# A change to a kernel

A Trainium2 kernel in Tile. Each change is traced through the code before it is run; then its result is given, and at the end why.

## The inputs

From the reference program:

~~~python
D_MODEL = 1024
BATCH = 1
SEQ = 256
DEPTH = 1
MEM_LEN = 256
D_CONV = D_MODEL
CONV_KERNEL = 31
D_SHORT = D_MODEL
SHORT_KERNEL = 3
D_POOL = D_MODEL
POOL_WINDOWS = (2, 4, 8, 16)
N_POOL_GROUPS = 4
POOL_GROUP = D_POOL // N_POOL_GROUPS
N_BRANCHES = 3
D_IN_PROJ = 2 * D_CONV + 3 * D_SHORT + D_POOL + N_BRANCHES * D_MODEL
N_XHEADS = 4
XHEAD_DIM = D_MODEL // N_XHEADS
N_EXPERTS = 32
TOP_K = 4
D_EXPERT = D_MODEL
SWIGLU_LIMIT = 7.0
SWIGLU_ALPHA = 1.702
EXPERT_BLOCK = 128
DEEPNORM_ALPHA = float((2 * DEPTH) ** 0.25)
DEEPNORM_BETA = float((8 * DEPTH) ** -0.25)
LN_EPS = 1e-5
DEPTH_2 = 2
HEAD_DIM = 64
N_SB_HEADS = 8
N_MOBA_HEADS = 8
N_ATT_HEADS = N_SB_HEADS + N_MOBA_HEADS
ATT_W = N_ATT_HEADS * HEAD_DIM
SB_QBLOCK = 128
MOBA_BLOCK = 256
MOBA_TOPK = 3
MOBA_QBLOCK = 32
N_RET_HEADS = 4
RET_DK = D_MODEL // N_RET_HEADS
RET_DV = 2 * RET_DK
RET_QK_W = N_RET_HEADS * RET_DK
RET_V_W = N_RET_HEADS * RET_DV
RET_CHUNK = 128
D_FF = -(-8 * D_MODEL // 768) * 256
def setup_inputs(seed=0):
    out = dict(first_inputs(seed))
    for name, value in second_inputs(seed + 1).items():
        if name != "x":
            out[name + "_2"] = value
    return out
def setup_inputs(seed=0):
    import zlib
    import numpy as np
    out = dict(_drawn_inputs(seed))
    spreads = {}
    factors = {'mem_ln_g': 4.962,
     'mem_ln_b': 2.891,
     'ln_a_b': 4.214,
     'b_a_out': 3.791,
     'b_gu': 8.0,
     'b_down': 8.0,
     'ret_gn_2': 2.883}
    for name, (base, spread) in spreads.items():
        noise = np.random.default_rng([zlib.crc32(name.encode()), seed]).standard_normal(out[name].shape)
        drawn = base * np.exp(spread * noise) if base else spread * noise
        out[name] = __import__('jax').numpy.asarray(drawn.astype(out[name].dtype))
    for name, factor in factors.items():
        out[name] = (out[name] * factor).astype(out[name].dtype)
    return out
~~~

## The kernel

This version passes the check below. Parts that the changes do not touch are left out, as marked.

~~~python
import math
from collections import deque
from contextlib import ExitStack
import numpy as np
import concourse.bass as bass
import concourse.tile as tile
from concourse import mybir
from concourse._compat import with_exitstack
F32 = mybir.dt.float32
F32R = mybir.dt.float32r
I32 = mybir.dt.int32
AF = mybir.ActivationFunctionType
# ... lines 13 to 15 left out
D = 1024
T = 256
NCH = 8
NE = 32
CAP = 64
DFF = 2816
NFF = DFF // 128
# ... lines 23 to 29 stand in the diff
QP = ()
HB = 3
PJ = (2, 2, 2, 3, 4, 4)
FIRST = 0
QKV = [('k', 0), ('q', 0), ('v', 0), ('k', 1), ('q', 1), ('v', 1)]
NB = 3
TP = 7
UTAP = 4
AHD = (0, 0, 0, 2)
AZ = 4
LAG = ((1, 1), (1, 1))
# ... lines 41 to 60 stand in the diff
    ("mem_ln_g", 8), ("mem_ln_b", 8), ("b_in", 72), ("conv_a_w", 31 * 8), ("conv_a_b", 8),
    ("ln_a_g", 8), ("ln_a_b", 8), ("b_a_out", 8), ("conv_b_w", 24), ("pool_scale", 8),
    ("ln1_g", 8), ("ln1_b", 8), ("ln2_g", 8), ("ln2_b", 8), ("ln3_g", 8), ("ln3_b", 8),
    ("ada_b_2", 96), ("norm_gains_2", 32), ("ret_gn_2", 16), ("final_norm_2", 8), ("c_2", 8),
# ... lines 65 to 74 left out
def _pack(slices):
    n = len(slices)
    while len(slices) % 16:
        slices.append(slices[-1])
# ... lines 79 to 90 left out
def host_layout(inp):
    A = {k: np.asarray(v) for k, v in inp.items()}
# ... lines 93 to 98 left out
    for n, w in VECS:
        v = A[n]
        if n == "conv_a_w":
# ... lines 102 to 109 left out
    sec = {"a1": 0, "a2": 1, "gb": 2, "gc": 3, "v": 4, "pool": 5, "ga": 6, "gb_": 7, "gc_": 8}
    def wi(s, j):
        return _slices(win, slice(sec[s] * 1024 + j * 256, sec[s] * 1024 + j * 256 + 256))
    sl = []
# ... lines 114 to 122 stand in the diff
        sl += wi("gc_", j)
    for j in range(4):
        sl += wi("gb_", j) + _slices(A["w_b_out"][0], _blk(j))
    for j in range(4):
        sl += wi("ga", j)
    for n, js in (("w_xk", (0, 4)), ("w_xv", (0, 4)), ("w_a_out", (0, 4)), ("w_mix_out", (0, 4)), ("w_xq", (0, 4)), ("w_xo", (0, 4))):
        for j in range(*js):
            sl += _slices(A[n][0], _blk(j))
    r["wpre"], _ = _pack(sl)
    ada = A["ada_w_2"].transpose(1, 0, 2).reshape(1024, 12288)
    r["wadb"] = np.ascontiguousarray(ada.T.reshape(24, 4, 128, 1024).transpose(0, 2, 1, 3))
    r["cb"] = np.ascontiguousarray(np.broadcast_to(A["c_2"], (128, 1024)))
# ... lines 135 to 137 left out
    sl = []
    for n, half in QKV:
        for j in range(2):
            sl += _slices({"k": wk, "q": wq, "v": wv}[n], _blk(2 * half + j))
    for rows in ((slice(512, 1024), slice(0, 512)) if FIRST else (slice(0, 512), slice(512, 1024))):
        for j in range(4):
            sl += _slices(A["att_w_o_2"][0][rows], _blk(j))
# ... lines 145 to 152 left out
    sl += ffn(0)
    ri = A["ret_w_in_2"][0]
    for h in range(4):
        for j in range(2):
            sl += _slices(ri, _blk(16 + 2 * h + j))
        sl += _slices(ri, _blk(h)) + _slices(ri, _blk(4 + h))
        for j in range(2):
            sl += _slices(ri, _blk(8 + 2 * h + j))
    for rows in (slice(0, 1536), slice(1536, 2048)):
        for j in range(4):
            sl += _slices(A["ret_w_o_2"][0][rows], _blk(j))
    sl += ffn(1)
    r["wpost"], _ = _pack(sl)
    r["rw"] = np.ascontiguousarray(A["router_w"][0].reshape(8, 128, NE).transpose(1, 0, 2))
    r["rb"] = np.ascontiguousarray(np.broadcast_to(A["router_b"][0][None], (128, NE)))
    r["wgu"] = np.ascontiguousarray(A["w_gu"][0].reshape(NE // 2, 2, NCH, 128, 2 * D).transpose(0, 2, 3, 1, 4))
# ... lines 169 to 180 left out
    cst.append(np.broadcast_to(ci.reshape(1, 64), (128, 64)))
# ... lines 182 to 193 left out
    caus = np.where(k[:, None] >= q[None, :], 0.0, NEG)
# ... lines 195 to 199 left out
    for h in range(4):
        lg = np.log1p(-(2.0 ** (-5.0 - h)))
        d = q[None, :] - k[:, None]
        d0 = np.where(d >= 0, np.exp(lg * np.maximum(d, 0)), 0.0)
# ... lines 204 to 207 left out
INS = ["xT", "memT", "cols", "wpre", "wadb", "cb", "wpost", "rw", "rb", "wgu", "wdn", "bgu", "bdn", "cst", "cst2", "cst3", "cst4", "dec"]
class Weights:
    GR = 4
    def __init__(self, B, dram, share):
        self.B, self.dram, self.share = B, dram, share
        self.i = self.j = 0
        self.ready = deque()
        self.ins = ()
# ... lines 216 to 219 left out
    def load(self, g, parts=None):
        if parts is None and (g in self.raw or g >= self.dram.shape[0]):
# ... lines 222 to 228 left out
    def split(self, eng=None):
        g, s = divmod(self.j, 16)
        self.load(g)
        nc = self.B.nc
        src = self.raw[g][:, s:s + self.GR, :]
        if self.aside and self.j // self.GR in self.aside:
            eng = nc.gpsimd
        if self.j in self.place:
            wh, wl = self.place.pop(self.j)
        else:
            wh = self.B.wp.tile([128, self.GR, 256], F32R, tag="wh", name="wh")
            wl = self.B.wp.tile([128, self.GR, 256], F32R, tag="wl", name="wl")
        self.ins = (nc.scalar.activation(wh, src, AF.Copy).ins,
                    (eng or nc.vector).tensor_tensor(wl, src, wh.bitcast(F32), op=ALU.subtract).ins)
        self.ready.append((wh, wl))
        self.j += self.GR
        if s + self.GR == 16:
            del self.raw[g]
    def prefetch(self, n, eng=None):
        while self.j < self.i + n * self.GR:
            self.split(eng)
    def next(self):
        k = self.i % self.GR
        if k == 0:
            if self.i == self.j:
                self.split()
            self.cur = self.ready.popleft()
        self.i += 1
        return self.cur[0][:, k, :], self.cur[1][:, k, :]
# ... lines 258 to 260 left out
def program(ctx: ExitStack, tc: tile.TileContext, A, out, stop=None):
# ... lines 262 to 265 left out
    V, S, G, PE = nc.vector, nc.scalar, nc.gpsimd, nc.tensor
    cp = ctx.enter_context(tc.tile_pool(name="cp", bufs=1))
    B.raw = ctx.enter_context(tc.tile_pool(name="raw", bufs=RB))
    tp = ctx.enter_context(tc.tile_pool(name="tp", bufs=TP))
    ps = ctx.enter_context(tc.tile_pool(name="ps", bufs=4, space=PSUM))
    def tmp(shape=(128, 256), tag="t", dt=F32, bufs=None):
        return tp.tile(list(shape), dt, tag=tag, name="tmp_" + tag, bufs=bufs)
    def psum(shape, tag="mm", bufs=None):
        return ps.tile(list(shape), F32, tag=tag, name="ps_" + tag, bufs=bufs)
    X0 = cp.tile([128, NCH, T], F32, name="X0")
# ... lines 276 to 291 left out
    def col(name, c, w=1):
        return cols[:, COL[name] + c:COL[name] + c + w]
    S.activation(tmp((128, 1), tag="junk", bufs=2), eps5, AF.Sigmoid)
# ... lines 295 to 299 left out
    bg = deque()
    def paced():
        es = ExitStack()
        for i in (*wst.ins, *also):
            es.enter_context(tc.issue_after(i))
        return es
# ... lines 306 to 313 left out
    spare = [lambda: None]
    class Part:
        def __init__(self, st, XH, XL, width):
            self.st, self.XH, self.XL, self.width = st, XH, XL, width
            self.pts = [psum([128, width]) for _ in range(2)]
            self.k = 0
        def run(self, n):
            for k in range(self.k, self.k + n):
                wh, wl = self.st.next()
# ... lines 323 to 328 left out
    def product(st, XH, XL, kcs, evac, taps=0, width=T, mid={}, rest=None, ahead=0):
        spare[0]()
        pts = [psum([128, width]) for _ in range(2)]
        n = len(kcs)
        with ExitStack() as es:
            for i, kc in enumerate(kcs):
                wh, wl = st.next()
                if i in mid:
                    es.enter_context(tc.issue_after(mid[i]()))
# ... lines 338 to 349 left out
        if rest is None:
            out()
        else:
            rest.append(out)
        pump(taps % 2)
    def product_tok(st, XH, XL, kcs, evac, taps=0):
        spare[0]()
        pts = [psum([128, 256]) for _ in range(2)]
        n = len(kcs)
        for i, kc in enumerate(kcs):
            wh, wl = st.next()
# ... lines 361 to 373 left out
    def columns(H, L, *vs):
        for k, v in enumerate(vs):
            split(H[:, :, T + k], L[:, :, T + k], v)
    def scaled(H, L, c, x, g):
        i = S.activation(H[:, c, :T], x, AF.Copy, scale=g)
        V.scalar_tensor_tensor(L[:, c, :T], x, g, H[:, c, :T].bitcast(F32), op0=ALU.mult, op1=ALU.subtract)
        return i.ins
# ... lines 381 to 384 left out
    def split(dst_h, dst_l, src):
        return (S.activation(dst_h, src, AF.Copy).ins,
                V.tensor_tensor(dst_l, src, dst_h.bitcast(F32), op=ALU.subtract).ins)
    def behind(*ins):
        es = ExitStack()
        for i in ins:
            es.enter_context(tc.issue_after(i))
        return es
    def spread(dst, v, E):
        for t in range(2):
            d = tmp((128, 128))
            if E is S:
                i = S.activation(d, ident, AF.Copy, scale=v[:, t:t + 1])
            else:
                i = E.tensor_scalar(d, ident, v[:, t:t + 1], None, op0=ALU.mult)
            j = PE.matmul(dst[:, t * 128:t * 128 + 128], ones, d, start=True, stop=True)
        return j.ins
    class Stat:
        def __init__(self, center):
            self.center = center
            self.n = 0
            self.ins = None
            self.t = tp.tile([128, 2, T], F32, tag="stat", name="stat", bufs=2)
            self.late = []
        def add(self, r):
            n = self.n
            self.n += 1
            sq = self.t[:, 0, :]
            q = sq if n == 0 else tmp(tag="sq", bufs=2) if n > 5 else tmp()
            self.ins = S.activation(q, r, AF.Square).ins
            if n > 5:
                self.late.append((q, r))
            elif n == 0:
                if self.center:
                    G.tensor_copy(self.t[:, 1, :], r)
            else:
                if self.center:
                    G.tensor_tensor(self.t[:, 1, :], self.t[:, 1, :], r, op=ALU.add)
                G.tensor_tensor(sq, sq, q, op=ALU.add)
        def finish(self, eps, bank=False):
            self.sums()
            self.roots(eps, bank)
            return self.nm
        def sums(self):
            with behind(self.ins):
                S.activation(tmp((128, 1), tag="junk", bufs=2), eps5, AF.Sqrt)
            self.e = e = psum([128, 2, 2], tag="st", bufs=2)
            for i in range(1 + self.center):
                for t in range(2):
                    w = slice(128 * t, 128 * t + 128)
                    xs = [self.t[:, i, w]] + [x[i][:, w] for x in self.late]
                    for n, x in enumerate(xs):
                        i_ = PE.matmul(e[:, i, t:t + 1], x, mean[:, 0:1], start=(n == 0), stop=(n == 2))
            return i_.ins
        def roots(self, eps, bank=False):
            e = self.e
            rs = tmp((128, 2), tag="rs", bufs=2)
            mu = None
            if self.center:
                nm, m2 = tmp((128, 2), tag="nm", bufs=2), tmp((128, 2), tag="m2", bufs=2)
                V.tensor_scalar(nm, e[:, 1], -1.0, None, op0=ALU.mult)
                V.tensor_tensor(m2, nm, nm, op=ALU.mult)
                V.tensor_tensor(rs, e[:, 0], m2, op=ALU.subtract)
                S.activation(rs, rs, AF.Sqrt, bias=eps)
                if bank:
                    both = psum([128, 2, T], tag="st", bufs=2)
                    mu = both[:, 0]
                    spread(mu, nm, S)
                else:
                    b = psum([128, T], tag="st", bufs=2)
                    spread(b, nm, V)
                    mu = tmp(tag="mu", bufs=1)
                    S.activation(mu, b, AF.Copy)
            else:
                S.activation(rs, e[:, 0], AF.Sqrt, bias=eps)
            V.reciprocal(rs, rs)
            b = both[:, 1] if bank else psum([128, T], tag="st", bufs=2)
            i_ = spread(b, rs, S)
            self.nm = mu, b
            return i_
    line = []
    def normal(src, dst, H, L, c, nm, g, b, func=None, bank=False):
        mu, rs = nm
        x = src[:, c, :]
        if c == 0:
            line.clear()
# ... lines 471 to 477 stand in the diff
            y = psum([128, T], tag="tp", bufs=2)
            S.activation(y, t, func, bias=b)
            line.append(split(H[:, c, :], L[:, c, :], y)[1])
            return
        if H is not None:
            S.activation(H[:, c, :], t, AF.Identity, bias=b)
            line.append(V.scalar_tensor_tensor(L[:, c, :], t, b, H[:, c, :].bitcast(F32), op0=ALU.add, op1=ALU.subtract).ins)
        if dst is not None:
            if H is None and c % 2:
                S.activation(dst[:, c, :], t, AF.Identity, bias=b)
            else:
                G.tensor_scalar(dst[:, c, :], t, b, None, op0=ALU.add)
# ... lines 490 to 492 left out
    ADA = cp.tile([128, 96], F32, name="ADA")
    late = deque([*range(6), 8, 9, 6, 7, 10, 11, 14, 15, 12, 13, 16, 17, 20, 21, 18, 19, 22, 23])
    vec = [None, 0, 0]
# ... lines 496 to 510 stand in the diff
    def vector_ada(n=1):
        for _ in range(n):
            if vec[0] is None:
                if not coming:
                    ada_load()
                if not coming:
                    return
                vec[:] = [coming[0][0], 0, coming.popleft()[1]]
# ... lines 519 to 533 stand in the diff
    rwx = cp.tile([128, NCH, 33], F32, name="rwx")
    rc = cp.tile([128, 2, NE], F32, name="rc")
    gain_ = cp.tile([128, 4, 8], F32, name="gain_")
    sc = cp.tile([128, NCH, 4], F32, name="sc")
    kc = cp.tile([128, 4], F32, name="kc")
    k12 = cp.tile([128, 2, NCH], F32, name="k12")
    mod = ADA.rearrange("p (l s c) -> p l s c", l=2, s=6)
    def gain(n):
        l, i = divmod(n, 2)
        V.scalar_tensor_tensor(gain_[:, n], mod[:, l, 1 + 3 * i], 1.0, col("norm_gains_2", 8 * n, 8), op0=ALU.add, op1=ALU.mult)
    def norm_constants():
        g, b = col("ln3_g", 0, 8), col("ln3_b", 0, 8)
        G.memset(sc[:, :, 0], 1.0 / D)
        V.scalar_tensor_tensor(sc[:, :, 1], g, 1.0 / D, g, op0=ALU.mult, op1=ALU.mult)
        V.scalar_tensor_tensor(sc[:, :, 2], g, 1.0 / D, b, op0=ALU.mult, op1=ALU.mult)
        V.scalar_tensor_tensor(sc[:, :, 3], b, 1.0 / D, b, op0=ALU.mult, op1=ALU.mult)
        p = psum([128, NCH, 4], tag="tp", bufs=2)
# ... lines 551 to 554 left out
        V.tensor_tensor(k12[:, 0], g, gain_[:, 0], op=ALU.mult)
        V.tensor_tensor(k12[:, 1], b, gain_[:, 0], op=ALU.mult)
    def router_constants():
        rw = tmp((128, NCH, NE))
        nc.sync.dma_start(rw, A["rw"])
# ... lines 560 to 568 stand in the diff
        for k in range(NCH):
# ... lines 570 to 575 stand in the diff
        B.wp = wp
        def pair(tag, dt=F32):
            t = pre.tile([128, 2, NCH, T], F32, tag=tag, name="pair" + tag)
            t = t if dt is F32 else t.bitcast(dt)
# ... lines 580 to 582 left out
        cvap = pre.tile([128, NCH * (T + 288)], F32, tag="B", name="cvap")
        CV = cvap[:, :NCH * T].rearrange("p (c t) -> p c t", c=NCH)
        ap_ = cvap[:, NCH * T:].rearrange("p (c t) -> p c t", c=NCH)
        XH, XL = pair("A", F32R)
        for h in range(2):
            s = slice(4 * h, 4 * h + 4)
            split(XH[:, s], XL[:, s], X0[:, s])
# ... lines 590 to 599 stand in the diff
                w = ap_[:, c, 2 + k:2 + k + T]
                t = tmp(tag="n", bufs=NB)
                S.activation(t, w, AF.Copy, scale=col("conv_a_w", c * 31 + k))
                if side:
                    G.tensor_tensor(side[0], side[0], t, op=ALU.add)
# ... lines 605 to 615 stand in the diff
            product(wst, XH, XL, R8, lambda m, p: a1.append(p), taps=TAPS[0])
            def glu(m, p, j=j):
                c = 2 * j + m
                sg = tmp()
                S.activation(sg, p, AF.Sigmoid, bias=col("b_in", 8 + c))
                V.scalar_tensor_tensor(ap_[:, c, 32:32 + T], a1[m], col("b_in", c), sg, op0=ALU.add, op1=ALU.mult)
            product(wst, XH, XL, R8, glu, taps=TAPS[0])
            conv_ops(2 * j)
            conv_ops(2 * j + 1)
        PH, PL = pair("C", F32R)
        pads = cp.tile([128, 3 * 544 + 516], F32, tag="z", name="pads")
# ... lines 627 to 634 stand in the diff
            for i in range(j + 1):
                sh = 1 << i
                d = wa[i % 2]
                G.tensor_tensor(d[:, :, 16:], src[:, :, 16:], src[:, :, 16 - sh:272 - sh], op=ALU.add)
# ... lines 639 to 643 left out
            G.tensor_tensor(hd, src[:, :, 16:32], cinv[:, 16 * j:16 * j + 16].unsqueeze(1).to_broadcast([128, 2, 16]), op=ALU.mult)
            G.tensor_tensor(pd[:, :, 0:16], hd, up[:, :, 16:32], op=ALU.subtract)
            split(PH[:, 2 * j:2 * j + 2], PL[:, 2 * j:2 * j + 2], pd)
        YH, YL = pair("D", F32R)
# ... lines 648 to 654 stand in the diff
                S.activation(t, p, AF.Identity, bias=col("b_in", 24 + 2 * j + m))
                gcs.append(t)
            product(wst, XH, XL, R8, gate_c, taps=TAPS[2])
            us = []
            def v_bc(m, p, j=j):
                c = 2 * j + m
                q = cvp[m]
                V.scalar_tensor_tensor(q[:, 2:], p, col("b_in", 32 + c), gcs[m], op0=ALU.add, op1=ALU.mult)
                u = tmp()
                S.activation(u, q[:, 0:T], AF.Copy, scale=col("conv_b_w", c * 3))
                for k in (1, 2):
                    V.scalar_tensor_tensor(u, q[:, k:k + T], col("conv_b_w", c * 3 + k), u, op0=ALU.mult, op1=ALU.add)
                us.append(u)
            product(wst, XH, XL, R8, v_bc, taps=TAPS[2])
            def gate_b(m, p, j=j):
                c = 2 * j + m
                y = tmp()
# ... lines 672 to 677 stand in the diff
                c = 2 * g + m
                S.activation(M[:, c, :], p, AF.Copy, scale=col("pool_scale", c))
            product(wst, PH, PL, [2 * g, 2 * g + 1], pw, taps=TAPS[3])
        for j in range(4):
            def gcm(m, p, j=j):
                c = 2 * j + m
                sg = tmp()
# ... lines 685 to 690 stand in the diff
        for c in range(NCH):
            st.add(MT[:, c, :])
        for j in range(4):
            gs = []
            def gate(m, p, j=j):
                sg = tmp()
                S.activation(sg, p, AF.Sigmoid, bias=col("b_in", 56 + 2 * j + m))
                gs.append(sg)
# ... lines 699 to 705 left out
        nm = st.finish(eps5, True)
        MH, ML = pair("C", F32R)
        for c in range(NCH):
            normal(MT, None, MH, ML, c, nm, col("mem_ln_g", c), col("mem_ln_b", c), bank=True)
        SG, KT = pair("D")
        for j in range(4):
            def ga(m, p, j=j):
                S.activation(SG[:, 2 * j + m, :], p, AF.Sigmoid, bias=col("b_in", 48 + 2 * j + m))
            product(wst, XH, XL, R8, ga, taps=TAPS[7])
        def keys(j):
            def kk(m, p):
                S.activation(KT[:, 2 * j + m, :], p, AF.Copy)
            product(wst, MH, ML, R8, kk, taps=TAPS[8])
        def vals(j):
            def vv(t, p):
                S.activation(VT[:, j, t, :], p, AF.Copy)
            product_tok(wst, MH, ML, R8, vv, taps=TAPS[8])
        VT = cvap[:, NCH * T:2 * NCH * T].rearrange("p (j t n) -> p j t n", j=4, t=2)
# ... lines 724 to 741 stand in the diff
        QH, QL = pair("C", F32R)
        for j in range(4):
            def ya(m, p, j=j):
                c = 2 * j + m
                t = tmp()
                V.scalar_tensor_tensor(t, p, col("b_a_out", c), SG[:, c, :], op0=ALU.add, op1=ALU.mult)
                x = tmp()
# ... lines 749 to 759 stand in the diff
        columns(H1, L1, col("ln1_g", 0, 8), col("ln1_b", 0, 8))
        QT = SG
        st = Stat(True)
        for j in range(4):
            def ev(m, p, j=j):
                c = 2 * j + m
                V.scalar_tensor_tensor(X1[:, c, :], X0[:, c, :], ALPHA, p, op0=ALU.mult, op1=ALU.add)
                st.add(X1[:, c, :])
                st.ins = scaled(H1, L1, c, X1[:, c, :], col("ln1_g", c))
            product(wst, QH, QL, R8, ev)
        rb1 = tmp(tag="rb", bufs=1)
        st1 = st
        def roots1():
            r = st1.roots(eps5)
            S.activation(rb1, st1.nm[1], AF.Copy)
            return r
        if stop == "x1":
            return debug(X0)
        probs, turned, exp_ins = {}, {}, []
        def scores(h):
            sp = psum([128, 2, T], tag="tp", bufs=2)
# ... lines 781 to 788 left out
            for t in range(2):
                exp_ins[:] = [S.activation(e[:, t, :], sp[:, t, :], AF.Exp, bias=mx[:, t:t + 1], scale=1.0 / 16.0, accum_out=sm[:, t:t + 1]).ins]
            V.reciprocal(sm, sm)
            for t in range(2):
                E = V if t else G
                E.tensor_scalar(e[:, t, :], e[:, t, :], sm[:, t:t + 1], None, op0=ALU.mult)
# ... lines 795 to 804 left out
        def heads_out(h):
            pts = turned.pop(h)
            for m in range(2):
# ... lines 808 to 811 left out
                S.activation(OH[:, c, :], op, AF.Copy)
                V.tensor_tensor(OL[:, c, :], op, OH[:, c, :].bitcast(F32), op=ALU.subtract)
        moec = pre.tile([128, D], F32, tag="cb", name="moec")
# ... lines 815 to 826 left out
        for j in range(4):
            def qq(m, p, j=j):
                a = aside(p, 2)
                t = tmp()
                V.scalar_tensor_tensor(t, st1.nm[0], a[:, 0:1], p[:, :T], op0=ALU.mult, op1=ALU.add)
                V.tensor_tensor(t, t, rb1, op=ALU.mult)
                S.activation(QT[:, 2 * j + m, :], t, AF.Identity, bias=a[:, 1:2])
            product(wst, H1, L1, R8, qq, taps=6, width=T + 2, mid=mids.get(j, {}), rest=held if j == 0 else None)
            for c in range(3 * j - 3, min(NCH, 3 * j)):
                if c >= 0:
                    bg.append(lambda c=c: normal(X1, X0, None, None, c, (st1.nm[0], rb1), col("ln1_g", c), col("ln1_b", c)))
            for i, f in enumerate(steps):
                if 0 <= j - i:
                    bg.append(lambda f=f, h=j - i: f(h))
        pump(1000)
        with tc.issue_after(exp_ins[0]):
            S.activation(tmp((128, 1), tag="junk", bufs=2), eps5, AF.Sqrt)
        bg.append(lambda: heads_out(2))
        bg.append(lambda: turn_probs(3))
        bg.append(lambda: heads_out(3))
        x2t = single().rearrange("p (t a) n -> p t (a n)", t=2)
        lp = [psum([128, 33], tag="st", bufs=2) for _ in range(2)]
        ssq = tp.tile([128, T], F32, tag="sq", name="ssq", bufs=2)
        for j in range(4):
            def ev(m, p, j=j):
                c = 2 * j + m
                V.scalar_tensor_tensor(X0[:, c, :], X0[:, c, :], ALPHA, p, op0=ALU.mult, op1=ALU.add)
                if c == 0:
                    S.activation(ssq, X0[:, c, :], AF.Square)
                elif c < 6:
                    q = tmp()
                    S.activation(q, X0[:, c, :], AF.Square)
# ... lines 859 to 862 left out
            if j == 3:
                late_sq = tmp((128, 2, T), tag="pd2", bufs=1)
                for m in range(2):
                    S.activation(late_sq[:, m], X0[:, 6 + m, :], AF.Square)
            for m in range(2):
                c = 2 * j + m
                for t in range(2):
                    w = slice(t * 128, t * 128 + 128)
                    PE.matmul(lp[t], X0[:, c, w], rwx[:, c], start=(c == 0), stop=(c == 7))
            if j == 3:
                es = psum([128, 2], tag="tp", bufs=2)
                for t in range(2):
                    w = slice(t * 128, t * 128 + 128)
                    PE.matmul(es[:, t:t + 1], ssq[:, w], mean[:, 0:1], start=True, stop=False)
                    for m in range(2):
                        es_ins = PE.matmul(es[:, t:t + 1], late_sq[:, m, w], mean[:, 0:1], start=False, stop=(m == 1)).ins
            with tc.issue_after(es_ins) if j == 3 else ExitStack():
                p = psum([128, 2, 2, 128], tag="tp", bufs=2)
                for m in range(2):
                    for t in range(2):
                        PE.transpose(p[:, t, m], X0[:, 2 * j + m, t * 128:t * 128 + 128], ident)
                S.activation(x2t[:, :, 256 * j:256 * j + 256], p.rearrange("p t m n -> p t (m n)"), AF.Copy)
# ... lines 885 to 888 left out
        V.tensor_tensor(m2, nmu, nmu, op=ALU.mult)
        V.tensor_tensor(m2, es, m2, op=ALU.subtract)
        S.activation(sd, m2, AF.Sqrt, bias=eps5)
        V.reciprocal(sd, sd)
        L = cp.tile([128, 2, NE], F32, name="L")
# ... lines 894 to 898 left out
        V.tensor_tensor(nb, nmu, sd, op=ALU.mult)
        S.activation(x2t[:, 0], x2t[:, 0], AF.Identity, scale=sd[:, 0:1], bias=nb[:, 0:1])
        G.tensor_scalar(x2t[:, 1], x2t[:, 1], nmu[:, 1:2], sd[:, 1:2], op0=ALU.add, op1=ALU.mult)
    sums = {}
    def stats(c):
        if c == 0:
# ... lines 905 to 912 left out
            columns(*sums["u"], k12[:, 0], k12[:, 1], mod[:, 0, 0], mod[:, 0, 0])
        q = tmp()
        if c in QP:
            G.tensor_tensor(q, X0[:, c, :], X0[:, c, :], op=ALU.mult)
        else:
            sums["ins"] = S.activation(q, X0[:, c, :], AF.Square).ins
        scaled(*sums["u"], c, X0[:, c, :], k12[:, 0, c:c + 1])
        for k, x, w in (("a", X0[:, c, :], 3), ("q", q, 2)):
# ... lines 921 to 923 left out
    def begin(n):
        if not lead:
            w = B.raw.tile([128, 2, 8, 256], F32, tag="raw", name="wfirst").bitcast(F32R)
            post_w.place.update({4 * g: (w[:, 0, 4 * g:4 * g + 4], w[:, 1, 4 * g:4 * g + 4]) for g in range(2)})
            post_w.prefetch(2)
            lead.append(Part(post_w, *sums["u"], T + 4))
# ... lines 930 to 938 stand in the diff
    if stop == "x3":
        return debug(X0)
    wst = post_w
    wst.aside = ASIDE
    with tc.tile_pool(name="wp2", bufs=3, reuse_waits="tile") as wp, tc.tile_pool(name="post", bufs=1, reuse_waits="tile") as post:
        B.wp = wp
        nones = post.tile([128, 128], F32, name="nones")
        G.memset(nones, -1.0)
        HH = cp.tile([128, NCH, T], F32R, tag="z", name="HH")
        HL = post.tile([128, NCH, T], F32R, name="HL")
        first = deque()
        def project_h(evac, taps=0, into=None):
            if first:
                U, w, fix, mid = first.popleft()
# ... lines 953 to 958 left out
                if lead:
                    pts = lead.pop().pts
                    held.append(lambda: [out(m, pts[m]) for m in range(2)])
                    return
                product(wst, *U, R8, out, taps=taps if k > (UB - 2 if w == 2 else UB3 - 3) else max(taps, UTAP if w == 2 else UT), width=T + w, mid=mid, rest=held if k == UB - 1 and w == 2 else None)
                if chains and k == UB3 - CH:
                    chains.popleft()()
                if not first:
                    pump(1000)
                    bg.extend(backs)
                    backs.clear()
            else:
                product(wst, HH, HL, R8, evac, taps=taps)
        chains = deque()
        held = []
        def modulated(st, n):
            l, i = divmod(n, 2)
            columns(*st.U, mod[:, l, 3 * i], mod[:, l, 3 * i])
            rb = tmp(tag="rb", bufs=1)
            def roots():
                r = st.roots(eps6)
                S.activation(rb, st.nm[1], AF.Copy)
                return r
            def fix(p, y=None):
                a = aside(p, 1)
                t = tmp()
                y = tmp() if y is None else y
                i = V.tensor_tensor(t, p[:, :T], rb, op=ALU.mult).ins
                also[:] = [i, S.activation(y, t, AF.Identity, bias=a[:, 0:1]).ins]
# ... lines 988 to 994 stand in the diff
                chain()
                also.clear()
                return r
            for k in range(UB):
                first.append((st.U, 2, fix, {0: {6: st.sums}, 1: {2: roots_then}}.get(k, {})))
        def gated_add(n, XH, XL, kcs, part=False, taps=0):
# ... lines 1001 to 1006 left out
            for j in range(4):
                def ev(m, p, j=j):
                    c = 2 * j + m
                    V.scalar_tensor_tensor(X0[:, c, :], p, mod[:, l, 2 + 3 * i, c:c + 1], X0[:, c, :], op0=ALU.mult, op1=ALU.add)
                    if not part:
                        st.add(X0[:, c, :])
                    if U:
                        st.ins = scaled(*U, c, X0[:, c, :], gain_[:, n + 1, c:c + 1])
                product(wst, XH, XL, kcs, ev, taps=taps, ahead=AHD[j] if U else 0)
            return st
        def rotary(pts, cos, sin, dst):
            a, b, d, e = (tmp() for _ in range(4))
# ... lines 1019 to 1024 left out
        def ffn(st, n):
            modulated(st, n)
            with tc.tile_pool(name="ffn", bufs=1, reuse_waits="tile") as fp:
                FH = fp.tile([128, NFF, T], F32R, name="FH")
                FL = fp.tile([128, NFF, T], F32R, name="FL")
                for j in range(NFF // 2):
                    sgs = []
                    def gt(m, p):
                        sg = tmp()
                        S.activation(sg, p, AF.Silu)
                        sgs.append(sg)
                    project_h(gt)
                    def upp(m, p, j=j):
# ... lines 1038 to 1040 left out
                        split(FH[:, c, :], FL[:, c, :], x)
                    project_h(upp)
                return gated_add(n, FH, FL, list(range(NFF)))
        with behind(sums["ins"]):
            table = S.activation(tmp((128, 1), tag="junk", bufs=2), eps5, AF.Sqrt).ins
# ... lines 1046 to 1050 left out
        u = [tmp((128, 2), tag="u", bufs=8) for _ in range(6)]
        V.tensor_scalar(nmu3, s1, -1.0, None, op0=ALU.mult)
        V.tensor_tensor(u[0], s1, s1, op=ALU.mult)
        V.tensor_tensor(u[1], s2, u[0], op=ALU.subtract)
        S.activation(u[1], u[1], AF.Sqrt, bias=eps5)
        V.tensor_tensor(u[2], s4, nmu3, op=ALU.mult)
        V.scalar_tensor_tensor(u[2], u[2], 2.0, s3, op0=ALU.mult, op1=ALU.add)
# ... lines 1058 to 1060 left out
        V.tensor_tensor(u[2], u[2], rs3, op=ALU.mult)
        V.scalar_tensor_tensor(u[2], u[3], 2.0, u[2], op0=ALU.mult, op1=ALU.add)
        V.tensor_tensor(u[4], u[2], rs3, op=ALU.mult)
        root = S.activation(u[4], u[4], AF.Sqrt, bias=kc[:, 3:4]).ins
# ... lines 1065 to 1071 stand in the diff
            S.activation(nmb, nmc, AF.Copy)
            spread(rrc, rr3, V)
            i = spread(rmc, rm3, S)
# ... lines 1075 to 1086 stand in the diff
                G.tensor_tensor(y, t, w, op=ALU.add)
                also[:] = [i, j]
                return y
            V.tensor_tensor(t, t, rrc, op=ALU.mult)
            i = V.scalar_tensor_tensor(t, rmc, a[:, 1:2], t, op0=ALU.mult, op1=ALU.add).ins
# ... lines 1092 to 1107 stand in the diff
                    G.tensor_tensor(x, x, rsb, op=ALU.mult)
                    S.activation(x, x, AF.Identity, scale=col("ln3_g", c), bias=col("ln3_b", c))
                else:
                    V.scalar_tensor_tensor(x, x, col("ln3_g", c), rsb, op0=ALU.mult, op1=ALU.mult)
                    G.tensor_scalar(x, x, col("ln3_b", c), None, op0=ALU.add)
            for c in range(NCH):
                bg.append(lambda c=c: h0(c))
# ... lines 1115 to 1117 left out
            i = scale3()
            held.pop()()
            return i
        chains.append(chain3)
# ... lines 1122 to 1136 stand in the diff
            cm, sm_, caus3, strict = c2[:, 0:256], c2[:, 256:512], c2[:, 512:896], c2[:, 896:1024]
            ntri = c2[:, 1024:1152]
            OH = at.tile([128, NCH, T], F32R, name="OH")
# ... lines 1140 to 1142 left out
            def values(c, aT, VT, base):
# ... lines 1144 to 1150 left out
                S.activation(OH[:, c, :], p, AF.Copy)
# ... lines 1152 to 1158 left out
            def project(n, half, taps):
                KT, QT, VT = qkv[half]
                if n != "v":
                    dst = {"k": KT, "q": QT}[n]
                    for j in range(2):
                        into = None
                        if half == 0:
                            def ev(m, p, dst=dst, j=j):
                                S.activation(dst[:, 2 * j + m, :], p, AF.Copy, scale=0.125 if dst is QT else 1.0)
                            if dst is KT:
                                def into(m, j=j):
                                    return KT[:, 2 * j + m, :]
                        else:
                            got = []
                            def ev(m, p, dst=dst, j=j, got=got):
                                got.append(p)
# ... lines 1175 to 1178 left out
                for j in range(2):
                    def vv(t, p, j=j):
                        S.activation(VT[:, t, 256 * j:256 * j + 256], p, AF.Copy)
                    product_tok(wst, HH, HL, R8, vv, taps=taps)
            state, aT = {}, {}
            last_exp = [None]
            def sb_scores(h):
                c, x = divmod(h, 2)
                KT, QT, _ = qkv[0]
                row = slice(64 * x, 64 * x + 64)
                z = psum([128, 384], tag="tp", bufs=2)
# ... lines 1190 to 1193 left out
                S.activation(az, az, AF.Exp, scale=-1.0)
                S.activation(az, az, AF.Ln, bias=1.0)
# ... lines 1196 to 1211 left out
            def mb_scores(h):
                g, r = divmod(h, 4)
                KT, QT, _ = qkv[1]
                row = slice(32 * r, 32 * r + 32)
                sp_ = psum([128, 384], tag="tp", bufs=2)
# ... lines 1217 to 1223 left out
                for q in range(2):
                    w = slice(128 * q, 128 + 256 * q)
                    V.tensor_tensor_reduce(s[:, w], sp_[:, w], caus3[:, w], 0.125, 8.0 * NEG, op0=ALU.add, op1=ALU.max, accum_out=mx[:, q:q + 1])
                V.tensor_scalar(mx, mx, -1.0, None, op0=ALU.mult)
                for q in range(2):
                    w = slice(128 * q, 128 + 256 * q)
                    last_exp[0] = S.activation(s[:, w], s[:, w], AF.Exp, bias=mx[:, q:q + 1], accum_out=sm[:, q:q + 1])
# ... lines 1231 to 1243 left out
            def schedule(first, second, half):
                lag, late = LAG[half]
                for n in range(8 + lag + late):
                    if n < 8:
                        bg.append(lambda n=n: first(n))
                    if 0 <= n - lag < 8:
                        bg.append(lambda n=n: second(n - lag))
                    c, x = divmod(n - lag - late, 2)
                    if x == 1 and c >= 0:
                        bg.append(lambda c=c: values(4 * half + c, [aT.pop(2 * c), aT.pop(2 * c + 1)], qkv[half][2], 128 * c))
            pace[0] = True
            heads = {1: (mb_scores, mb_turn), 0: (sb_scores, sb_after)}
            for i, (n, half) in enumerate(QKV):
                if i == HB:
                    schedule(*heads[FIRST], FIRST)
                project(n, half, PJ[i])
            pump(1000)
            if FIRST:
                with tc.issue_after(last_exp[0].ins):
                    S.preload_act_table_set("natural_log_exp_and_others")
            schedule(*heads[1 - FIRST], 1 - FIRST)
            pump(PP)
            gated_add(0, OH, OL, list(range(4 * FIRST, 4 * FIRST + 4)), part=True, taps=PT)
# ... lines 1267 to 1269 left out
            st = gated_add(0, OH, OL, list(range(4 - 4 * FIRST, 8 - 4 * FIRST)))
        if stop == "y0":
            return debug(X0)
        st = ffn(st, 1)
        if stop == "f0":
            return debug(X0)
        modulated(st, 2)
        with tc.tile_pool(name="ret", bufs=1, reuse_waits="tile") as rt:
# ... lines 1278 to 1282 left out
            def retain(h, QR, KR, vt, sg):
# ... lines 1284 to 1289 left out
                def inner():
                    ip = psum([128, 384], tag="tp", bufs=2)
# ... lines 1292 to 1352 left out
        st = ffn(st, 3)
        nm = st.finish(eps6)
# ... lines 1355 to 1358 left out
def experts(tc, A, B, pre, mo, tmp, psum, X0, consts, Stat, normal, col, eps5, L, x2t, nmu, sd, bgu, es_ins, stats, spread, norm_constants, begin):
    nc = tc.nc
    V, S, G, PE = nc.vector, nc.scalar, nc.gpsimd, nc.tensor
# ... lines 1362 to 1368 left out
    def raw(shape, name):
# ... lines 1370 to 1375 left out
        if tag:
            return pre.tile(shape, F32, tag=tag, name=name)
# ... lines 1378 to 1417 left out
    V.tensor_tensor(eq, L, fourth, op=ALU.is_equal)
    V.tensor_tensor(gt, L, fourth, op=ALU.is_gt)
# ... lines 1420 to 1422 left out
    V.tensor_reduce(cnt, gt, axis=AX.X, op=ALU.add)
# ... lines 1424 to 1429 left out
    V.tensor_tensor(mask, mask, gt, op=ALU.add)
# ... lines 1431 to 1444 left out
        V.tensor_tensor(ex, ex, mask, op=ALU.mult)
    V.tensor_reduce(sm, ex, axis=AX.X, op=ALU.add)
# ... lines 1447 to 1483 left out
    acc = X0
    def residual():
# ... lines 1486 to 1488 left out
        mu = tmp(tag="mu", bufs=1)
# ... lines 1490 to 1530 left out
    def overflow_of(work, e, x):
        pc, gc = tmp((128, 2, 1), tag="mx"), tmp((128, 2, 1), tag="sm")
# ... lines 1533 to 1650 left out
~~~

## The check

Each version is built for the chip and then run in the instruction-level simulator with its race detector on. The run must end, and the outputs must be finite and agree with the reference within bounds. A version can fail by a data race, a semaphore race, a deadlock, NaN or inf, wrong values, a read of memory that it has not written, or a refusal by the build. The simulator fills memory that was never written with NaN and refuses most reads of bytes that still belong to an earlier tile. Tile gives a tile its slot at its first write; tiles of one tag take their slots in the order in which the code first writes them, while other ready work may be reordered; a deadlock over slots is found when the kernel is built.

## Change 1, to the kernel above

~~~diff
--- before.py
+++ after.py
@@ -23,7 +23,6 @@
 ALPHA = float(2.0 ** 0.25)
 NEG = -1e30
 BK = 1
-F3 = 1
 WD = 15
 SK = 7
 BG = (2, 2, 4)
@@ -41,20 +40,18 @@
 PP = 4
 PT = 9
 KH = 7
-DUE = '0001111111111111111'
+DUE = '0000001111111111222'
 UT = 6
 CH = 2
 RB = 5
 SCR = 256
 PAT = (None, 'A', None, 'D', 'B', None, None, 'C', None)
-POOLED = (0, 2)
-AHEAD = (1, 0)
-EARLY = '00000111111122222222'
+LEFT = (18, 0)
+EARLY = '11111111' + '1111' + '0000' + '0000' + '2222' + '1111' + '0000' + '0000'
 UB3 = 4
 K3 = 4
-GA = (1, 3, 5, 7)
-GB = ()
-ASIDE = (3, 5, 7, 9)
+ASIDE = (2, 3, 4, 5, 6, 7, 8, 9, 10, 11)
+SILU = 5
 TAPS = (6, 6, 6, 3, 8, 7, 7, 8, 8)
 UB = 4
 VECS = [
@@ -114,9 +111,7 @@
     for j in range(4):
         sl += wi("a1", j) + wi("a2", j)
     for j in range(4):
-        sl += wi("pool", j)
-    for j in range(4):
-        sl += wi("gc", j) + wi("v", j) + wi("gb", j)
+        sl += wi("pool", j) + wi("gc", j) + wi("v", j) + wi("gb", j)
     for g in range(4):
         sl += _slices(A["pool_w"][0, g], slice(0, 256))
     for j in range(4):
@@ -471,7 +466,7 @@
         if mu is not None:
             E = G if c % 3 == 2 and not bank else V
             E.tensor_tensor(x, x, mu, op=ALU.add)
-        t = tmp(tag="n", bufs=NB)
+        t = psum([128, T], tag="tp", bufs=2) if bank and mu is None else tmp(tag="n", bufs=NB)
         with behind(*line[-2:-1]):
             V.scalar_tensor_tensor(t, x, g, rs, op0=ALU.mult, op1=ALU.mult)
         if func is not None:
@@ -496,15 +491,14 @@
     coming = deque()
     cbs = []
     where = [0]
-    def silu_c(pool, after=None):
+    def silu_c(pool):
         cb = pool.tile([128, D], F32, tag="cb", name="cb")
         nc.sync.dma_start(cb, A["cb"])
-        with paced() if after is None else behind(after):
-            i = S.activation(cb, cb, AF.Silu).ins
+        with paced():
+            S.activation(cb, cb, AF.Silu)
         cbs[:] = [cb]
-        return i
     def ada_load():
-        if late:
+        if len(late) > LEFT[where[0]]:
             w, g = B.raw.tile([128, 4, D], F32, tag="raw", name="wadb"), late.popleft()
             nc.sync.dma_start(w, A["wadb"][g])
             coming.append((w, g))
@@ -519,15 +513,11 @@
             w, i, g = vec
             k = 4 * g + i
             with paced():
-                if i < POOLED[where[0]]:
-                    G.tensor_tensor(w[:, i, :], w[:, i, :], cbs[0], op=ALU.mult)
-                    S.activation(w[:, i, :], w[:, i, :], AF.Copy, accum_out=ADA[:, k:k + 1])
-                else:
-                    V.tensor_tensor_reduce(w[:, i, :], w[:, i, :], cbs[0], 1.0, 0.0, op0=ALU.mult, op1=ALU.add, accum_out=ADA[:, k:k + 1])
+                V.tensor_tensor_reduce(w[:, i, :], w[:, i, :], cbs[0], 1.0, 0.0, op0=ALU.mult, op1=ALU.add, accum_out=ADA[:, k:k + 1])
                 if i == 3:
                     V.tensor_tensor(ADA[:, k - 3:k + 1], ADA[:, k - 3:k + 1], col("ada_b_2", k - 3, 4), op=ALU.add)
             vec[1] += 1
-            if i == 2 and AHEAD[where[0]] and len(late) > 18:
+            if i == 2:
                 ada_load()
             if i == 3:
                 vec[0] = None
@@ -560,9 +550,11 @@
         nc.sync.dma_start(rc[:, 1], A["rb"])
         rwb = tmp((128, NCH, NE))
         G.memset(rwx[:, :, NE:], 1.0 / D)
+        yield
         for k in range(NCH):
             G.tensor_scalar(rwx[:, k, :NE], rw[:, k], col("ln2_g", k), None, op0=ALU.mult)
             G.tensor_scalar(rwb[:, k], rw[:, k], col("ln2_b", k), None, op0=ALU.mult)
+        yield
         p = psum([128, 2, NE], tag="tp", bufs=2)
         for k in range(NCH):
             PE.matmul(p[:, 0], ones, rwx[:, k, :NE], start=(k == 0), stop=(k == NCH - 1))
@@ -570,6 +562,7 @@
             PE.matmul(p[:, 1], ones, rwb[:, k], start=(k == 0), stop=(k == NCH - 1))
         V.tensor_tensor(rc[:, 1], p[:, 1], rc[:, 1], op=ALU.add)
         V.tensor_copy(rc[:, 0], p[:, 0])
+        yield
     mid = ctx.enter_context(ExitStack())
     pre = mid.enter_context(tc.tile_pool(name="pre", bufs=1, reuse_waits="tile"))
     with tc.tile_pool(name="wp", bufs=3, reuse_waits="tile") as wp:
@@ -590,10 +583,14 @@
         nc.sync.dma_start(cst, A["cst"])
         for c in range(NCH):
             G.memset(ap_[:, c, 0:32], 0.0)
+        accs = {}
         def conv_ops(c):
-            acc = CV[:, c, :]
+            def acc():
+                if c // 2 not in accs:
+                    accs[c // 2] = psum([128, 2, T], tag="tp", bufs=2)
+                return accs[c // 2][:, c % 2, :]
             def first():
-                S.activation(acc, ap_[:, c, 2:2 + T], AF.Identity, bias=col("conv_a_b", c), scale=col("conv_a_w", c * 31))
+                S.activation(acc(), ap_[:, c, 2:2 + T], AF.Identity, bias=col("conv_a_b", c), scale=col("conv_a_w", c * 31))
             bg.append(first)
             side = []
             def other(k):
@@ -605,11 +602,11 @@
                 else:
                     side.append(t)
             def tap(k):
-                V.scalar_tensor_tensor(acc, ap_[:, c, 2 + k:2 + k + T], col("conv_a_w", c * 31 + k), acc, op0=ALU.mult, op1=ALU.add)
+                V.scalar_tensor_tensor(acc(), ap_[:, c, 2 + k:2 + k + T], col("conv_a_w", c * 31 + k), acc(), op0=ALU.mult, op1=ALU.add)
             for k in range(1, 31):
                 bg.append(lambda k=k, f=other if k % 3 == 2 else tap: f(k))
-            bg.append(lambda: G.tensor_tensor(acc, acc, side[0], op=ALU.add))
-            bg.append(lambda: cst_.add(acc))
+            bg.append(lambda: V.tensor_tensor(CV[:, c, :], acc(), side[0], op=ALU.add))
+            bg.append(lambda: cst_.add(CV[:, c, :]))
         cst_ = Stat(True)
         for j in range(4):
             a1 = []
@@ -627,8 +624,8 @@
         up, *wa = (pads[:, 544 * i:544 * i + 544].rearrange("p (m t) -> p m t", m=2) for i in range(3))
         for t in (up, *wa):
             G.memset(t[:, :, 0:16], 0.0)
-        for j in range(4):
-            def pool_in(m, p, j=j):
+        def pooling(j):
+            def pool_in(m, p):
                 S.activation(up[:, m, 16:], p, AF.Identity, bias=col("b_in", 40 + 2 * j + m))
             product(wst, XH, XL, R8, pool_in, taps=TAPS[1])
             src = up
@@ -648,7 +645,7 @@
         cvp = [pads[:, 1632 + 258 * i:1890 + 258 * i] for i in range(2)]
         for t in cvp:
             G.memset(t[:, 0:2], 0.0)
-        for j in range(4):
+        def gated(j):
             gcs = []
             def gate_c(m, p, j=j):
                 t = tmp()
@@ -672,6 +669,9 @@
                 V.scalar_tensor_tensor(y, p, col("b_in", 16 + c), us[m], op0=ALU.add, op1=ALU.mult)
                 split(YH[:, c, :], YL[:, c, :], y)
             product(wst, XH, XL, R8, gate_b, taps=TAPS[2])
+        for j in range(4):
+            pooling(j)
+            gated(j)
         M = single()
         for g in range(4):
             def pw(m, p, g=g):
@@ -685,6 +685,12 @@
                 S.activation(sg, p, AF.Sigmoid, bias=col("b_in", 64 + c))
                 G.tensor_tensor(M[:, c, :], M[:, c, :], sg, op=ALU.mult)
             product(wst, XH, XL, R8, gcm, taps=TAPS[4])
+        silu_c(pre)
+        early_due = deque(int(x) for x in EARLY)
+        def early():
+            vector_ada(early_due.popleft())
+        ada_load()
+        spare[0] = early
         MT = B.raw.tile([128, NCH, T], F32, tag="raw", name="MT")
         nc.scalar.dma_start(MT, A["memT"])
         st = Stat(True)
@@ -724,18 +730,11 @@
         for j in range(4):
             keys(j)
         pump(1000)
-        silu_c(pre)
-        early_due = deque(int(x) for x in EARLY)
-        def early():
-            n = early_due.popleft()
-            if len(early_due) == 15:
-                ada_load()
-            vector_ada(n)
-        spare[0] = early
         pace[0] = False
         nm = cst_.finish(eps5, True)
         for j in range(4):
             vals(j)
+        routing = router_constants()
         AH, AL = pair("A", F32R)
         for c in range(NCH):
             normal(CV, None, AH, AL, c, nm, col("ln_a_g", c), col("ln_a_b", c), func=AF.Silu, bank=True)
@@ -749,11 +748,12 @@
                 G.tensor_tensor(x, M[:, c, :], t, op=ALU.add)
                 split(QH[:, c, :], QL[:, c, :], x)
             product(wst, AH, AL, R8, ya)
+            if j < 3:
+                next(routing)
         if stop == "m":
             for c in range(NCH):
                 V.tensor_tensor(M[:, c], QH[:, c].bitcast(F32), QL[:, c].bitcast(F32), op=ALU.add)
             return debug(M)
-        router_constants()
         X1 = CV
         H1 = cp.tile([128, NCH, T + 2], F32R, tag="z", name="H1")
         L1 = pre.tile([128, NCH, T + 2], F32R, tag="A", name="L1")
@@ -930,9 +930,7 @@
         lead[0].run(n)
     post_w = Weights(B, A["wpost"], 0)
     spare[0] = lambda: None
-    while vec[0]:
-        vector_ada()
-    assert len(late) == 18 and not coming
+    assert not vec[0] and not coming
     with tc.tile_pool(name="moe", bufs=1, reuse_waits="tile") as mo:
         experts(tc, A, B, pre, mo, tmp, psum, X0, (ident, tri, iota, ones, mean), Stat, normal, col, eps5, L, x2t, nmu, sd, bgu, es_ins, stats, spread, norm_constants, begin)
     mid.close()
@@ -988,7 +986,7 @@
                 return y
             def chain():
                 for c in range(NCH):
-                    bg.append(lambda c=c: normal(X0, None, HH, HL, c, (None, rb), gain_[:, n, c:c + 1], mod[:, l, 3 * i, c:c + 1]))
+                    bg.append(lambda c=c: normal(X0, None, HH, HL, c, (None, st.nm[1]), gain_[:, n, c:c + 1], mod[:, l, 3 * i, c:c + 1], bank=True))
             def roots_then():
                 r = roots()
                 held.pop()()
@@ -1065,7 +1063,7 @@
         V.reciprocal(rm3, u[4])
         V.tensor_tensor(rr3, rm3, rs3, op=ALU.mult)
         nmb = tmp(tag="mu", bufs=1)
-        nmc, rrc, rmc, rsc = (psum([128, T], tag=t, bufs=2) for t in ("tp", "st", "st", "tp"))
+        nmc, rrc, rmc, rsc = (b[:, i] for b in (psum([128, 2, T], tag="st", bufs=2) for _ in range(2)) for i in range(2))
         rsb = tmp(tag="sq", bufs=2)
         def scale3():
             spread(nmc, nmu3, S)
@@ -1075,12 +1073,14 @@
             i = spread(rsc, rs3, G)
             S.activation(rsb, rsc, AF.Copy)
             return i
+        n3 = [0]
         def fix3(p, y=None):
             a = aside(p, 3)
             t = tmp()
             y = tmp() if y is None else y
             V.scalar_tensor_tensor(t, nmb, a[:, 0:1], p[:, :T], op0=ALU.mult, op1=ALU.add)
-            if F3:
+            n3[0] += 1
+            if n3[0] % 2:
                 i = V.tensor_tensor(t, t, rrc, op=ALU.mult).ins
                 w = tmp()
                 j = S.activation(w, rmc, AF.Identity, scale=a[:, 1:2], bias=a[:, 2:3]).ins
@@ -1092,16 +1092,17 @@
             also[:] = [i, S.activation(y, t, AF.Identity, bias=a[:, 2:3]).ins]
             return y
         def chain3():
+            pairs = {}
             def h0(c):
                 a = X0[:, c, :]
-                E = G if c in GA else V
-                E.tensor_tensor(a, a, nmb, op=ALU.add)
-                w, v = (tmp(tag="n", bufs=NB) for _ in range(2))
+                V.tensor_tensor(a, a, nmc, op=ALU.add)
+                if c % 2 == 0:
+                    pairs[0] = psum([128, 2, T], tag="tp", bufs=2)
+                w, v = pairs[0][:, c % 2], tmp(tag="n", bufs=NB)
                 S.activation(w, rmc, AF.Identity, scale=k12[:, 1, c:c + 1], bias=mod[:, 0, 0, c:c + 1])
                 V.scalar_tensor_tensor(v, a, k12[:, 0, c:c + 1], rrc, op0=ALU.mult, op1=ALU.mult)
-                E = G if c in GB else V
-                E.tensor_tensor(v, v, w, op=ALU.add)
-                split(HH[:, c, :], HL[:, c, :], v)
+                V.tensor_tensor(w, v, w, op=ALU.add)
+                split(HH[:, c, :], HL[:, c, :], w)
             def back(c):
                 x = X0[:, c, :]
                 if BK:
@@ -1122,15 +1123,21 @@
         for k in range(UB3):
             first.append((sums["u"], 4, fix3, {1: {K3: now}}.get(k, {})))
         due = deque(int(x) for x in DUE)
+        cbp = post.tile([128, D], F32, name="cbp")
+        nc.sync.dma_start(cbp, A["cb"])
+        calls = [0]
         def later():
+            if calls[0] == SILU:
+                with paced():
+                    i = S.activation(cbp, cbp, AF.Silu).ins
+                cbs[:] = [cbp]
+                with tc.issue_after(i):
+                    S.preload_act_table_set("natural_log_exp_and_others")
+                ada_load()
+            calls[0] += 1
             vector_ada(due.popleft() if due else 1)
         spare[0] = later
         where[0] = 1
-        if FIRST:
-            silu_c(post, root)
-        else:
-            with tc.issue_after(silu_c(post, root)):
-                S.preload_act_table_set("natural_log_exp_and_others")
         with tc.tile_pool(name="att", bufs=1, reuse_waits="tile") as at:
             c2 = at.tile([128, A["cst2"].shape[1]], F32, name="cst2")
             nc.scalar.dma_start(c2, A["cst2"])
~~~

### Trace

1. The hunks, in order.
 - Constants: `F3`, `POOLED`, `AHEAD`, `GA`, `GB` go; `LEFT`, `SILU` arrive; `DUE`, `EARLY`, `ASIDE` change.
 - `host_layout`: slices interleaved as pool, gc, v, gb per j.
 - `normal`: `t` goes to PSUM tag "tp" when `bank and mu is None`.
 - `silu_c`, `ada_load`, `vector_ada`: no `after`, load limit `LEFT`, no pooled branch, always a load at `i == 2`.
 - `router_constants`: becomes a generator with three yields.
 - `conv_ops`: accumulator in PSUM "tp", [128,2,T] per channel pair.
 - `pooling(j)`/`gated(j)`: interleaved.
 - `early`: starts before `MT`, 36 entries; the drain loop becomes an assert.
 - `chain`: reads `st.nm[1]` in PSUM.
 - `nmc, rrc, rmc, rsc`: two "st" banks.
 - `fix3` alternates branches; `h0` uses a "tp" pair.
 - `cbp` in `post`, with Silu inside `later`.

2. Removed names. The printed uses of `F3`, `POOLED`, `AHEAD`, `GA`, `GB` are all removed in the diff. Left-out lines cannot be read for others.

3. Weight order. The loop now calls `pooling(j)` then `gated(j)`: one pool product, then gate_c, v_bc, gate_b. The pack is `wi("pool", j) + wi("gc", j) + wi("v", j) + wi("gb", j)`, eight slices each. For j=0 and j=3 alike the orders agree. `cvp` and its memsets precede the loop; it is columns 1632 up of `pads`, clear of `up`/`wa`, which end at 1632. `PH` and `YH` exist before the first call. No value changes.

4. Conv accumulator. One tile is 2*256*4 = 2048 bytes, exactly one bank. Channel 0: `first` creates `accs[0]` and ScalarE writes half 0; then VectorE taps read and write `acc()`; then `V.tensor_tensor(CV[:, c, :], acc(), side[0], ...)`. Channel 1 finds `accs[0]` and writes half 1 before reading it. Pair 3 is the fourth tile on two slots. Could two pairs interleave? `bg` is appended channel by channel and drained in order, so pair 0's last read precedes pair 1's first write. GpSimd touching PSUM? The old final add was on G with `acc`; it is now on V, and `other` uses only SBUF `t`/`side`. Each tap has one PSUM tensor input (`acc()`); the PSUM page of the Trainium skill says a second one would read as zeros, so one is legal. ScalarE and VectorE share the bank, but within one tensor, where Tile serializes same-bank pairs.

5. Other "tp" users while conv runs. Pool, gate and key evacuations as printed use "mm". The `MT` `normal` has `mu` from `finish(eps5, True)`, so `t` stays SBUF, and `func` is None. `pump(1000)` stands after `keys`, before the `CV` normal whose `y` takes "tp". `cst_.add(CV[:, c, :])` follows the write of that channel. Nothing remains here.

6. `EARLY` count. Length: 8+4*7 = 36. Products from `spare[0] = early`: gate and branch-b, 8 (from the weight pack, since lines 699-705 are left out); ga 4; keys 4; vals 4 (`product_tok` also calls `spare[0]()`); ya 4; mix 4; qq 4; xo 4. Sum 36. The old string had 20 for the last five groups, which agrees. No empty pop.

7. ADA count. Digits sum to 8+4+8+4 = 24 columns, six groups of four. `late` holds 24; `len(late) > LEFT[0]` = 18 permits six loads. Initial load is 1; each of groups 1 to 5 loads another at `i == 2`; the sixth finds len 18 and loads none. After column 24, `vec[0] = None` and `coming` is empty, so the assert holds. Groups 0-5 are s=0,1,2 of layer 0, which `gain_[:, 0]` and the first `mod` reads need.

8. `cb` against `moec`, both tag "cb" in `pre`. The last nonzero digits of `EARLY` belong to mix; `moec` is made after mix. Its first write therefore waits only for readers that come earlier in the code.

9. Raw slots. Five slots; `MT` can now coexist with a current wadb, an ahead wadb and weight groups. Can this cycle? `MT` is freed by `normal`, which needs the stats of `MT` and the "C" pair freed by earlier pool products. A wadb frees after VectorE ops needing `cbs[0]`, placed behind earlier `wst.ins`. A weight group frees by its splits, needing `wp` slots freed by earlier products. How far ahead loads run cannot be read from the print, since lines 222-228 are left out. No cycle is visible.

10. Router generator. `next` runs after ya j=0,1,2. First trip: DMAs and the memset. Second: `rwx` and `rwb`. Third: matmuls, `rc` writes. Third yield is the end, so all statements execute before the xo loop reads `rwx`. `rw` and `rwb` hold "t" slots across ya products; `rw` is freed by GpSimd ops needing its DMA, `cols` and a "t" slot for `rwb`, `rwb` by matmuls, so seven slots do not lock. "tp" is free of earlier long holders.

11. `DUE` with moved reads. Later products: of twelve qkv projections, the first takes `lead.pop()` and returns without `product`, leaving calls 0-10. Part `gated_add` is 11-14, the second is 15-18. New digits: six 0, ten 1, three 2. Columns by call 14: 9; by call 18: 10+6 = 16. Old: 12 and 16. Order begins 8,9,6,7. `gain(1)` needs groups 8,9, eight columns with the bias added at the eighth; that happens at call 13. Its call is left out; `gain_[:, 1]` is read only in the second `gated_add`, and 9 ≥ 8 at that call's entry. `modulated(st, 1)` reads s=3, groups 6,7, which needs all 16: met exactly. Afterwards one column per call, as before.

12. `cbp`. The DMA writes it when `post` opens; call 5 runs Silu in place, sets `cbs`, and loads; the first nonzero digit is call 6. So `cbs[0]` is never the dead `pre` tile at a read. `where[0] = 1` precedes every call, giving limit 0. Space: 4 KiB replaces the 4 KiB "cb" tile in `post`, no growth. The table preload still precedes the Exp/Ln work: `schedule` at i=3 only appends to `bg`, and call 5 is the start of the next product.

13. `nmc` and others. The comprehension makes two "st" tiles, A = (nmc, rrc), B = (rmc, rsc). Each `spread` matmul has `start=True, stop=True`; a later start clears bits, not data, per the PSUM page of the Trainium skill, so neighbours survive. Old code held both "st" slots through the same chain and both "tp" as well, so pressure on "tp" falls.

14. `h0`. For c=0 a "tp" pair is made; ScalarE writes `w` from `rmc`; VectorE computes `v` with one PSUM input (`rrc`); `w = v + w` and the split each take one PSUM input. `a + nmc` likewise. GpSimd is gone from this path, so `nmc` in PSUM is legal. `fix3`'s else branch pairs SBUF `t` with `rrc` or `rmc`, then adds the bias: the same formula.

15. `chain`. `rs` is `st.nm[1]`, set in `roots` before `chain()` runs. `mu` None gives `t` in "tp"; V reads `x` SBUF and `rs` PSUM; the H and L lines read PSUM `t` on S and V only, since `dst` is None. `behind(*line[-2:-1])` points at channel c-2, whose L op also frees the slot for channel c: same direction. "st" bank held by `rs` is released at the latest by `pump(1000)` when `first` empties, before the next `Stat`.

16. `ASIDE` moves more `wl` subtractions to GpSimd, on SBUF operands `src` and `wh`; legal and value-neutral.

17. Weighing. No fault follows from the printed lines. The riskiest new access is the "st"/"tp" PSUM held across queued work; it closes with the FIFO `bg` and the two `pump(1000)` lines. The residue is the left-out raw prefetch depth and the left-out `gain(1)` site. The forecast is a pass.

Verdict before the run: it passes the check (chance of passing: 83 in 100).

### Result

The version passed the check. It also gave the right result on a Trainium2 chip.

## Why change 1 passed

A near version read memory that it had not written, or went out of bounds:

~~~text
RuntimeError: Attempt to read data for sbuf tensor ADA_88 (id: 15) accessed memory that's partially uninitialized
~~~

From that version to this one:

~~~diff
--- before.py
+++ after.py
@@ -41,5 +41,5 @@
 PT = 9
 KH = 7
-DUE = '00000011111111111122'
+DUE = '0000001111111111222'
 UT = 6
 CH = 2
~~~

The schedule of the 96 `ADA` columns is where it could most easily have broken. With `where[0] = 1`, `later` computes as many columns as the next digit of `DUE`. Before `modulated(st, 1)` there are 19 such calls: 11 projections that reach `product` or `product_tok` (the first of twelve uses `lead.pop()`), then four for each `gated_add(0, ...)`.

`late` then yields groups 8, 9, 6, 7. So `columns(*st.U, mod[:, l, 3 * i], mod[:, l, 3 * i])` with n = 1 reads columns 24 to 31, which are groups 6 and 7. All 16 columns must be written by then. `'0000001111111111222'` sums to 16 over 19 digits.

The near string has 20 digits that also sum to 16, but its first 19 give 14, so columns 30 and 31 are unwritten. The strings agree through call 15, where both have 10 columns, so `gain(1)` is served alike. The message names `ADA` as partially uninitialized; the reader is likely this `columns` call, since the message names no instruction. The rule, from the code: each column must be written before the first read of it through `mod`. The simulator enforces it. The chip run also gave the right result.

The trace in hindsight. Step 11 decided it: 11 + 4 + 4 calls, 9 columns by call 14, 16 by call 18, "met exactly".

Step 11 also says `gain_[:, 1]` "is read only in the second `gated_add`". That is false: `chain` in `modulated(st, 1)` reads `gain_[:, n, c:c + 1]` too, later, so the forecast stands.

Step 13 says that the old code held both "tp" slots through the same chain and that pressure on "tp" falls. In the printed lines the old `nmc` and `rsc` are read only by the copies into `nmb` and `rsb`, and the new `h0` takes a "tp" pair for every two channels, so neither claim holds; the version passed all the same.

The site of `gain(1)` and the prefetch depth in step 9 rested on left-out lines. The pass settles both for this version, and the chip run gave the right result.

To carry over. When a string of per-call counts paces the writes of a table, sum its digits only up to the number of calls made before each read of the table; a correct total over a longer string proves nothing.
